# A change to a kernel

A Trainium2 kernel in Tile. Each change is traced through the code before it is run; then its result is given, and at the end why.

## The inputs

From the reference program:

~~~python
D_MODEL = 1024
BATCH = 1
SEQ = 512
DEPTH = 1
GRID_W = 64
N_MEM = 256
EPS = 1e-6
ATT_HEADS = 8
ATT_KV_HEADS = 2
ATT_HEAD_DIM = 64
ATT_WIDTH = ATT_HEADS * ATT_HEAD_DIM
KV_WIDTH = ATT_KV_HEADS * ATT_HEAD_DIM
ROPE_THETA = 10000.0
Q_BLOCK = 128
SGU_GROUPS = 4
SGU_WIDTH = 512
SGU_GROUP_CH = SGU_WIDTH // SGU_GROUPS
SGU_CHUNK = 128
IN_COLS = ATT_WIDTH + 2 * KV_WIDTH + 2 * SGU_WIDTH + 2 * D_MODEL
X_HEADS = 4
X_HEAD_DIM = 128
X_WIDTH = X_HEADS * X_HEAD_DIM
N_GROUPS = 4
EXPERTS_PER_GROUP = 4
N_EXPERTS = N_GROUPS * EXPERTS_PER_GROUP
TOP_K = 2
D_EXPERT = 512
kernel_name = "hybrid_gated_gqa_gmlp_hmoe_encoder"
_drawn_inputs = setup_inputs
def setup_inputs(seed: int = 0) -> dict:
    key = jax.random.key(seed)
    ks = iter(jax.random.split(key, 40))
    L = DEPTH
    f32 = jnp.float32
    def nrm(shape, scale):
        return jax.random.normal(next(ks), shape, f32) * scale
    def gain(shape):
        return 1.0 + 0.1 * jax.random.normal(next(ks), shape, f32)
    return {
        'x': nrm((BATCH, SEQ, D_MODEL), 1.0),
        'mem': nrm((BATCH, N_MEM, D_MODEL), 1.0),
        'g_mix': gain((L, D_MODEL)),
        'w_in': nrm((L, D_MODEL, IN_COLS), D_MODEL ** -0.5),
        'g_q': gain((L, ATT_HEAD_DIM)),
        'g_k': gain((L, ATT_HEAD_DIM)),
        'w_att_out': nrm((L, ATT_WIDTH, D_MODEL), ATT_WIDTH ** -0.5),
        'sgu_ln_g': gain((L, SGU_WIDTH)),
        'sgu_ln_b': nrm((L, SGU_WIDTH), 0.02),
        'w_s': nrm((L, SGU_GROUPS, SGU_CHUNK, SGU_CHUNK), 0.5 * SGU_CHUNK ** -0.5),
        'b_s': 1.0 + nrm((L, SGU_GROUPS, SGU_CHUNK), 0.1),
        'w_sgu_out': nrm((L, SGU_WIDTH, D_MODEL), SGU_WIDTH ** -0.5),
        'w_out': nrm((L, D_MODEL, D_MODEL), D_MODEL ** -0.5),
        'g_cross': gain((L, D_MODEL)),
        'g_mem': gain((L, D_MODEL)),
        'w_cq': nrm((L, D_MODEL, X_WIDTH), D_MODEL ** -0.5),
        'w_ckv': nrm((L, D_MODEL, 2 * X_WIDTH), D_MODEL ** -0.5),
        'w_co': nrm((L, X_WIDTH, D_MODEL), X_WIDTH ** -0.5),
        'g_moe': gain((L, D_MODEL)),
        'w_rg': nrm((L, D_MODEL, N_GROUPS), D_MODEL ** -0.5),
        'b_rg': nrm((L, N_GROUPS), 0.01),
        'w_re': nrm((L, D_MODEL, N_EXPERTS), D_MODEL ** -0.5),
        'b_re': nrm((L, N_EXPERTS), 0.01),
        'w_gate': nrm((L, N_EXPERTS, D_MODEL, D_EXPERT), D_MODEL ** -0.5),
        'w_up': nrm((L, N_EXPERTS, D_MODEL, D_EXPERT), D_MODEL ** -0.5),
        'w_down': nrm((L, N_EXPERTS, D_EXPERT, D_MODEL), D_EXPERT ** -0.5),
        'g_final': gain((D_MODEL,)),
    }
def setup_inputs(seed=0):
    import zlib
    import numpy as np
    out = dict(_drawn_inputs(seed))
    spreads = {}
    factors = {'g_q': 7.466,
     'g_k': 7.169,
     'sgu_ln_b': 6.183,
     'g_cross': 4.043,
     'b_rg': 20.104,
     'b_re': 12.583}
    for name, (base, spread) in spreads.items():
        noise = np.random.default_rng([zlib.crc32(name.encode()), seed]).standard_normal(out[name].shape)
        drawn = base * np.exp(spread * noise) if base else spread * noise
        out[name] = __import__('jax').numpy.asarray(drawn.astype(out[name].dtype))
    for name, factor in factors.items():
        out[name] = (out[name] * factor).astype(out[name].dtype)
    return out
~~~

## The kernel

This version passes the check below. Parts that the changes do not touch are left out, as marked.

~~~python
from contextlib import ExitStack
import concourse.bass as bass
import concourse.tile as tile
from concourse import mybir
from concourse._compat import with_exitstack
from concourse.masks import make_identity
F32 = mybir.dt.float32
F32R = mybir.dt.float32r
BF16 = mybir.dt.bfloat16
I32 = mybir.dt.int32
U32 = mybir.dt.uint32
AF = mybir.ActivationFunctionType
ALU = mybir.AluOpType
AX = mybir.AxisListType
PSUM = bass.MemoryType.PSUM
DRAM = bass.MemoryType.DRAM
P = 128
D = 1024
S = 512
NT = S // P
KT = D // P
EPS = 1e-6
NE = 16
NM = 256
# ... lines 25 to 30 stand in the diff
    V, A, G, T = nc.vector, nc.scalar, nc.gpsimd, nc.tensor
    L, R = "left", "right"
    def pool(name, bufs=1, **kw):
        return tc.tile_pool(name=name, bufs=bufs, **kw)
    const = ctx.enter_context(pool("const", side=L))
    sm = ctx.enter_context(pool("small", bufs=3, side=L))
    wpool = ctx.enter_context(pool("w", side=L))
    ps_ = ctx.enter_context(pool("ps", bufs=2, space=PSUM))
# ... lines 39 to 41 left out
    def bank(tag, name, shape=(P, 512), dt=F32):
        return ps_.tile(list(shape), dt, tag=tag, name=name)
    def bcast(dst, src, n, off=0):
        G.dma_start(dst, bass.AP(tensor=src.tensor, offset=src.offset + off, ap=[[0, P], [1, n]]))
    def halves(src, k):
        v = src.rearrange("p (k c) -> p k c", k=k // 2)
        return [v[:, i] for i in range(k // 2)]
    class Weights:
        def __init__(self):
            self.order, self.raw_free, self.hl_free = [], [], []
            self.raw, self.ready, self.slots = {}, {}, {}
            self.nd = self.ncv = 0
        def add_raw(self, pl, n, tag):
# ... lines 55 to 62 stand in the diff
                nc.sync.dma_start(r, src)
                self.raw[self.nd] = (r, (pl, tag))
                self.nd += 1
        def pump(self, n=1):
            for _ in range(n):
                self.issue()
# ... lines 69 to 71 left out
                src, name, k, onpool = self.order[c]
                r, slot = self.raw[c]
                pl, tag = self.hl_free.pop(0)
                h = pl.tile([P, 1024], F32R, tag="h" + tag, name=f"h{i}_{name}")
                l = pl.tile([P, 1024], F32R, tag="l" + tag, name=f"l{i}_{name}")
                rr = r[:, i * 1024:(i + 1) * 1024]
                A.activation(h, rr, AF.Copy)
                (G if onpool else V).tensor_tensor(l, rr, h, op=ALU.subtract)
                self.ready[c, i] = list(zip(halves(h, k), halves(l, k)))
                self.slots[c, i] = (pl, tag)
                if i:
                    del self.raw[c]
                    self.raw_free.append(slot)
                self.ncv += 1
            self.issue()
        def half(self, c, i):
            while (c, i) not in self.ready:
                n0 = self.ncv
                self.pump()
                assert self.ncv > n0, (c, i, self.order[c][1])
            return self.ready[c, i]
        def chunk(self, c):
            return self.half(c, 0) + self.half(c, 1)
        def done(self, c, i, n=1):
            self.hl_free.append(self.slots.pop((c, i)))
            del self.ready[c, i]
            self.pump(n)
        def done2(self, c, n=1):
# ... lines 100 to 109 stand in the diff
            W.order.append((we[e, j], f"e{e}_{j}", 4, j == POOLJ))
    for e in range(NE + 1):
        if e < NE:
            add_e(e, range(4))
        if e:
            add_e(e - 1, (4, 5))
    W.add_raw(wpool, 2, "rw")
    W.add_hl(wpool, 6, "b")
    xv = x.rearrange("(t p) d -> p t d", p=P)
    hpool_s = ExitStack()
    hpool = hpool_s.enter_context(pool("hT", side=R))
    hTH = hpool.tile([P, KT, S], F32R, name="hTH")
    hTL = hpool.tile([P, KT, S], F32R, name="hTL")
    mg_s = ExitStack()
    mg = mg_s.enter_context(pool("mg", side=L))
# ... lines 125 to 140 stand in the diff
    V.tensor_copy(identr, identf)
    def split(dst_h, dst_l, src):
        A.activation(dst_h, src, AF.Copy)
        V.tensor_tensor(dst_l, src, dst_h, op=ALU.subtract)
    def mm3(ps, terms, first=True, last=True):
        n = len(terms)
        for i, ((ah, al), (bh, bl)) in enumerate(terms):
# ... lines 148 to 170 stand in the diff
            T.transpose(pt[:, k, :], src[:, (g + k) * P:(g + k + 1) * P], identf)
        return pt
    def transposed(src, dh, dl, t, name):
# ... lines 174 to 253 stand in the diff
            for h in range(4):
                T.transpose(pq[:, h, :], qhl[t][:, g + h].rearrange("p a c -> p (a c)"), identr)
            A.activation(qst[:, g:g + 4, t * P:(t + 1) * P], pq, AF.Copy)
    jks = {0: norm(0)}
    transposed(jks[0], hTH, hTL, 0, "x0")
    W.pump(2)
    rope_tables()
    jks[1] = norm(1)
    W.pump(4)
    for t in range(NT):
# ... lines 264 to 281 stand in the diff
    def ln_consts():
        lnt["lg"] = ct("d", [P, 2, S], "lg")
        bcast(lnt["lg"].rearrange("p a c -> p (a c)"), lngb, 2 * S)
        lnt["bw"] = ct("d", [P, 2, 4, P], "bw")
        bcast(lnt["bw"][:, 0].rearrange("p a c -> p (a c)"), bs, 512)
        G.dma_start(lnt["bw"][:, 1], wsT)
    C_G = 0.7978845608028654 * 0.044715
    def gelu2(dst, ps, name):
        w = ct("pr", [P, dst.shape[-1]], f"gl_{name}")
        A.activation(w, ps, AF.Square)
        V.scalar_tensor_tensor(w, w, 1.0 / 0.044715, ps, op0=ALU.add, op1=ALU.mult)
        A.activation(w, w, AF.Tanh, scale=C_G)
# ... lines 294 to 300 stand in the diff
                    w = W.half(ch, i // 2)
                    mm3(ps, [((w[(2 * i + k) % 4][0][:, cc * P:(cc + 1) * P], w[(2 * i + k) % 4][1][:, cc * P:(cc + 1) * P]),
                              (hTH[:, 2 * i + k], hTL[:, 2 * i + k])) for k in range(2)], first=i == 0, last=i == 3)
                    if cc and i % 2:
                        W.done(ch, i // 2, 2)
                    if i == 3:
                        gelu2(uT[:, 2 * c + cc], ps, f"u{c}{cc}")
                    yield
    def sv_units():
        ln_consts()
# ... lines 311 to 317 stand in the diff
                    w = W.half(ch, i)
                    mm3(ps[:, :256], [(hsl(t, 4 * i + k), w[k]) for k in range(4)], first=i == 0, last=i == 1)
                    if t == NT - 1:
                        W.done(ch, i, 2)
                    if i:
                        gelu2(vgs[t // 2][:, t % 2, c * 256:(c + 1) * 256], ps[:, :256], f"v{c}{t}")
                    yield
                    if c and i:
                        ln(t)
    def ln(t):
        vg = vgs[t // 2][:, t % 2]
        st = sm.tile([P, 6], F32, tag="bst", name=f"bst{t}")
# ... lines 330 to 338 stand in the diff
    def vm(t):
        vg = vgs[t // 2][:, t % 2]
        pm = bank("F", f"vm{t}")
        for g in range(4):
            T.matmul(pm[:, g * P:(g + 1) * P], vg[:, g * P:(g + 1) * P], lnt["bw"][:, 1, g], start=True, stop=True)
        tm = ct("pr", [P, 4, P], f"tm{t}")
        V.tensor_tensor(tm, pm.rearrange("p (g c) -> p g c", g=4), lnt["bw"][:, 0], op=ALU.add)
        us = uT[:, :, t * P:(t + 1) * P]
        V.scalar_tensor_tensor(us, tm, 0.5, us, op0=ALU.mult, op1=ALU.mult)
    oT = at.tile([P, 4, S], F32, name="oT")
    sst, ptt = {}, {}
    def s_unit(u):
        h, t = divmod(u, NT)
        ps = bank("S", f"s{u}")
        qs = qst[:, h, t * P:(t + 1) * P]
        T.matmul(ps, qs, kst[:, h // 4, 0, :], start=True, stop=False)
        T.matmul(ps, qs, kst[:, h // 4, 1, :], start=False, stop=True)
        mx = sm.tile([P, 1], F32, tag="mx", name=f"mx{u}")
        V.tensor_reduce(mx, ps, axis=AX.X, op=ALU.max)
# ... lines 358 to 364 stand in the diff
        pr, sx = sst[u]
        rx = sm.tile([P, 1], F32, tag="rx", name=f"rx{u}")
        V.reciprocal(rx, sx)
        V.tensor_scalar(pr, pr, rx, None, op0=ALU.mult)
    def t_unit(u):
        j, tt = divmod(u, 2)
        if tt == 0:
            ptt[j] = (ct("c", [P, 4, 256], f"pth{j}", F32R), ct("c", [P, 4, 256], f"ptl{j}", F32R))
        pt = tr4(sst[u][0], 0, f"p{u}")
        s_ = slice(tt * P, (tt + 1) * P)
        split(ptt[j][0][:, :, s_], ptt[j][1][:, :, s_], pt)
    def pv_unit(j):
        h, hf = divmod(j, 2)
        po = bank("O", f"po{j}")
        for kt in range(4):
# ... lines 380 to 409 stand in the diff
        h_ = ct(tag, [P, 2, S], f"{name}h{i}", F32R)
        l_ = ct(tag, [P, 2, S], f"{name}l{i}", F32R)
        split(h_, l_, src[:, 2 * i:2 * i + 2])
        return [(h_[:, k], l_[:, k]) for k in range(2)]
# ... lines 414 to 458 stand in the diff
    xr = xp.tile([P, NT, D], F32, name="xr")
    cr_s = ExitStack()
    cr = cr_s.enter_context(pool("cross", side=R))
    for t in range(NT):
        G.dma_start(xr[:, t, :], xv[:, t, :])
    gmem = cr.tile([P, D], F32, tag="gain", name="gmem")
    bcast(gmem, gv, D, 2 * D)
    mT = cr.tile([P, 2, KT, NM], F32R, tag="D", name="mT")
    mj = []
    for t in range(2):
# ... lines 469 to 479 stand in the diff
    gx = {}
# ... lines 481 to 487 stand in the diff
                    if c == 0 or i == 0:
                        mm3(pso[t], [(mS[t][4 * c + 2 * i + k], w[k]) for k in range(2)],
                            first=c == 0 and i == 0, last=False)
                    else:
                        mm3(pso[t], [(mS[t][6 + k], w[k]) for k in range(2)], first=False)
                        xs = xr[:, t, n * 512:(n + 1) * 512]
# ... lines 494 to 503 stand in the diff
        V.scalar_tensor_tensor(jk, xr[:, t, :], rs, gx["c"], op0=ALU.mult, op1=ALU.mult)
        return jk
    mg_s.close()
    kvs = ExitStack()
    kv2 = kvs.enter_context(pool("kv2", side=R))
    raw2 = ctx.enter_context(pool("raw2", side=L))
    W.add_raw(raw2, 2, "rx")
# ... lines 511 to 517 stand in the diff
        mm3(ps[:, :NM], [((w[k][0][:, cs], w[k][1][:, cs]), (mT[:, 0, k], mT[:, 1, k])) for k in range(KT)])
        if cc:
            W.done2(ch)
        split(k2[:, 0, 2 * c + cc], k2[:, 1, 2 * c + cc], ps[:, :NM])
    hj = {0: h2(0)}
    k2u(0, 0)
# ... lines 524 to 526 left out
    hj[2] = h2(2)
    k2u(1, 0)
    transposed(hj[1], h2H, h2L, 1, "c1")
    hj[3] = h2(3)
    k2u(1, 1)
    transposed(hj[2], h2H, h2L, 2, "c2")
# ... lines 533 to 543 stand in the diff
        split(v2[:, 0, t], v2[:, 1, t], pv2[t])
    q2 = cr.tile([P, 2, 4, S], F32R, tag="q2", name="q2")
# ... lines 546 to 559 stand in the diff
        sl = slice(t * P, (t + 1) * P)
        ps = bank("S", f"s2{nm_}", (P, 2, NM))
        for j in range(2):
            h = 2 * hp + j
            mm3(ps[:, j], [((q2[:, 0, h, sl], q2[:, 1, h, sl]), (k2[:, 0, h], k2[:, 1, h]))])
        mx = sm.tile([P, 2], F32, tag="mx2", name=f"mx2{nm_}")
        V.tensor_reduce(mx, ps, axis=AX.X, op=ALU.max)
        V.tensor_scalar(mx, mx, -sc2, None, op0=ALU.mult)
        if hp == 0:
            s2t[t] = cr.tile([P, 4, NM], F32, tag="P2", bufs=2, name=f"p2{t}")
        p2 = s2t[t][:, 2 * hp:2 * hp + 2]
        sx = sm.tile([P, 2], F32, tag="sx2", name=f"sx2{nm_}")
        for j in range(2):
            A.activation(p2[:, j], ps[:, j], AF.Exp, bias=mx[:, j:j + 1], scale=sc2, accum_out=sx[:, j:j + 1])
# ... lines 574 to 576 left out
    def t2u(t, hp):
        hf, tt = divmod(t, 2)
        if tt == 0 and hp == 0:
            pt2[hf] = cr.tile([P, 2, 8, 256], F32R, tag="E", bufs=2, name=f"pt2{hf}")
        pb = bank("T", f"p2T{t}_{hp}", (P, 4, P))
# ... lines 582 to 586 left out
        split(pt2[hf][:, 0, g4, s_], pt2[hf][:, 1, g4, s_], pb)
    o2 = {}
    def pv2u(hf):
        if not o2:
            o2["t"] = cr.tile([P, 2, 4, S], F32R, tag="D", name="o2")
        sl = slice(hf * 256, (hf + 1) * 256)
        for h in range(4):
            ps = bank("O", f"o2{hf}_{h}")
            mm3(ps[:, :256], [((v2[:, 0, m, h * P:(h + 1) * P], v2[:, 1, m, h * P:(h + 1) * P]),
                               (pt2[hf][:, 0, 2 * h + m], pt2[hf][:, 1, 2 * h + m])) for m in range(2)])
            split(o2["t"][:, 0, h, sl], o2["t"][:, 1, h, sl], ps[:, :256])
    rtr = ctx.enter_context(pool("rtr", side=L))
    def rt_(shape, name, dt=F32):
        return rtr.tile(shape, dt, name=name)
    wrs = rt_([P, KT, P], "wrs")
    G.dma_start(wrs, wr)
    gcs = rt_([P, KT], "gcs")
    G.dma_start(gcs, gcol)
    brs = rt_([P, 20], "brs")
    bcast(brs, br, 20)
    gmoe = cr.tile([P, D], F32, tag="gain", name="gmoe")
    bcast(gmoe, gv, D, 3 * D)
    io16 = rt_([P, NE], "io16")
    G.iota(io16, pattern=[[1, NE]], base=-99, channel_multiplier=0, allow_small_or_imprecise_dtypes=True)
    io128 = rt_([P, P], "io128", BF16)
    G.iota(io128, pattern=[[1, P]], base=0, channel_multiplier=0, allow_small_or_imprecise_dtypes=True)
    pid = rt_([P, 1], "pid")
    G.iota(pid, pattern=[[0, 1]], base=0, channel_multiplier=1, allow_small_or_imprecise_dtypes=True)
    iof = rt_([P, P], "iof")
    G.iota(iof, pattern=[[1, P]], base=0, channel_multiplier=-1, allow_small_or_imprecise_dtypes=True)
    tri = rt_([P, P], "tri", BF16)
    ones = rt_([P, P], "ones", BF16)
    G.memset(ones, 1.0)
    vals = rt_([P, NT, NE, 4], "vals", BF16)
    G.tensor_copy(vals[:, :, :, 0], pid[:, :, None].to_broadcast([P, NT, NE]))
    for t in range(NT):
        G.memset(vals[:, t, :, 1], float(t * P))
    G.memset(vals[:, :, :, 2], 1.0)
    lgt = rt_([P, NT, 20], "lgt")
    h3d = dr.tile([S, D], F32, name="h3d")
    ybuf = dr.tile([2 * S, D], F32, name="ybuf")
# ... lines 628 to 642 left out
    s2u(3, 1)
    pv2u(0)
    V.tensor_scalar(tri, iof, 0.0, None, op0=ALU.is_gt)
    V.tensor_tensor(wrs, wrs, gcs[:, :, None].to_broadcast([P, KT, P]), op=ALU.mult)
    h3T, h3r = {}, {}
    def wco(t):
# ... lines 649 to 661 stand in the diff
        rs, jk = h3r[t]
        for g in range(0, KT, 4):
            pt = tr4(xr[:, t, :], g, f"h3{t}")
            A.activation(h3T["t"][:, t % 2, g:g + 4], pt, AF.Copy)
        pl = bank("F", f"lg{t}")
        for k in range(KT):
            T.matmul(pl[:, :P], h3T["t"][:, t % 2, k], wrs[:, k], start=k == 0, stop=k == KT - 1)
        V.scalar_tensor_tensor(lgt[:, t, :], pl[:, :20], rs, brs, op0=ALU.mult, op1=ALU.add)
        V.scalar_tensor_tensor(jk, xr[:, t, :], rs, gmoe, op0=ALU.mult, op1=ALU.mult)
        G.dma_start(h3d[t * P:(t + 1) * P, :], jk)
# ... lines 672 to 684 left out
    def bc16(ap):
        return ap[:, :, None].to_broadcast([P, NT, NE])
    iob = io16[:, None, :].to_broadcast([P, NT, NE])
    ig = io16[:, None, 0:4].to_broadcast([P, NT, 4])
    glog, elog = lgt[:, :, 0:4], lgt[:, :, 4:20]
    gm = rt_([P, NT], "gm")
    V.tensor_reduce(gm, glog, axis=AX.X, op=ALU.max)
    gmb = gm[:, :, None].to_broadcast([P, NT, 4])
    cg = rt_([P, NT, 4], "cg")
    V.tensor_tensor(cg, glog, gmb, op=ALU.is_ge)
    V.tensor_tensor(cg, cg, ig, op=ALU.mult)
    gi = rt_([P, NT], "gi")
    V.tensor_reduce(gi, cg, axis=AX.X, op=ALU.min)
    V.tensor_tensor(cg, ig, gi[:, :, None].to_broadcast([P, NT, 4]), op=ALU.is_equal)
    msk = rt_([P, NT, 4, 4], "msk")
    V.tensor_copy(msk, cg[:, :, :, None].to_broadcast([P, NT, 4, 4]))
    msk = msk.rearrange("p t g e -> p t (g e)")
    em = rt_([P, NT, NE], "em")
    V.tensor_tensor(em, elog, msk, op=ALU.mult)
    V.tensor_scalar(msk, msk, 1.0e38, -1.0e38, op0=ALU.mult, op1=ALU.add)
    V.tensor_tensor(em, em, msk, op=ALU.add)
    def top(src, name):
        m = rt_([P, NT], f"m{name}")
        V.tensor_reduce(m, src, axis=AX.X, op=ALU.max)
        c = rt_([P, NT, NE], f"c{name}")
        V.tensor_tensor(c, src, bc16(m), op=ALU.is_ge)
        V.tensor_tensor(c, c, iob, op=ALU.mult)
        i = rt_([P, NT], f"i{name}")
        V.tensor_reduce(i, c, axis=AX.X, op=ALU.min)
        V.tensor_tensor(c, iob, bc16(i), op=ALU.is_equal)
        return m, i, c
    m1, i1, oh1 = top(em, "1")
    V.scalar_tensor_tensor(em, oh1, -3.0e38, em, op0=ALU.mult, op1=ALU.add)
    m2, i2, oh2 = top(em, "2")
    M = rt_([P, NT, NE], "M", BF16)
    V.tensor_tensor(M, oh1, oh2, op=ALU.add)
    pp = bank("O", "pos")
    cnt = bank("S", "cnt")
    for t in range(NT):
        for t2 in range(t + 1):
            T.matmul(pp[:, t * NE:(t + 1) * NE], tri if t2 == t else ones, M[:, t2], start=t2 == 0, stop=t2 == t)
# ... lines 726 to 728 left out
    V.tensor_tensor(ihi, i1, i2, op=ALU.max)
    hi = rt_([P, NT, NE], "hi")
    V.tensor_tensor(hi, iob, bc16(ihi), op=ALU.is_equal)
    V.tensor_scalar(vals[:, :, :, 3], hi, 512.0, None, op0=ALU.mult)
    posm = rt_([P, NT, NE], "posm")
    V.scalar_tensor_tensor(posm, pp[:, :NT * NE].rearrange("p (t e) -> p t e", t=NT), 1.0, M, op0=ALU.add, op1=ALU.mult)
    V.tensor_scalar(posm, posm, -1.0, None, op0=ALU.add)
# ... lines 736 to 738 left out
    mo = ctx.enter_context(pool("moe", bufs=2, side=R))
    raw3 = ctx.enter_context(pool("raw3", side=R))
    W.add_raw(raw3, 6, "ry")
    NXE = 2
    xes = []
    for i in range(NXE):
        t = mo.tile([P, D], F32, bufs=1, name=f"xe{i}")
        G.memset(t, 0.0)
        xes.append(t)
    scat = []
    def ids(name, pos_t, val_t, xe):
# ... lines 750 to 752 left out
        pi = bank("T", f"ids_{name}")
        for t in range(NT):
            T.matmul(pi[:, :4], oh[:, t], val_t(t), start=t == 0, stop=t == NT - 1)
        c4 = sm.tile([P, 4], F32, tag="c4", name=f"c4_{name}")
        V.tensor_copy(c4, pi[:, :4])
        f = sm.tile([P, 3], F32, tag="f3", name=f"f3_{name}")
        V.tensor_scalar(f[:, 0:1], c4[:, 2:3], -BIGI, BIGI, op0=ALU.mult, op1=ALU.add)
        V.scalar_tensor_tensor(f[:, 1:2], c4[:, 0:1], c4[:, 1:2], f[:, 0:1], op0=ALU.add, op1=ALU.add)
        V.tensor_tensor(f[:, 2:3], f[:, 1:2], c4[:, 3:4], op=ALU.add)
        ix = sm.tile([P, 2], I32, tag="ix", bufs=5, name=f"ix_{name}")
        V.tensor_copy(ix, f[:, 1:3])
        G.indirect_dma_start(out=xe, out_offset=None, in_=h3d,
                             in_offset=bass.IndirectOffsetOnAxis(ap=ix[:, 0:1], axis=0),
                             bounds_check=S - 1, oob_is_err=False)
        return ix
    def xtr(name, xe):
        xh = mo.tile([P, KT, P], F32R, tag="xh", name=f"xh_{name}")
        xl = mo.tile([P, KT, P], F32R, tag="xl", name=f"xl_{name}")
        transposed(xe, xh, xl, 0, f"xt_{name}")
        return xh, xl
    def htr(name, g):
        hh = mo.tile([P, 4, P], F32R, tag="hh", bufs=1, name=f"hh_{name}")
        hl = mo.tile([P, 4, P], F32R, tag="hl", bufs=1, name=f"hl_{name}")
        split(hh, hl, tr4(g, 0, f"h_{name}"))
        return hh, hl
    def proj(ps, st, k0, w, first, last):
        mm3(ps, [((st[0][:, k0 + k], st[1][:, k0 + k]), w[k]) for k in range(len(w))], first=first, last=last)
    def scatter(name, y, ix):
        return G.indirect_dma_start(out=ybuf, out_offset=bass.IndirectOffsetOnAxis(ap=ix[:, 1:2], axis=0),
                                    in_=y, in_offset=None, bounds_check=2 * S - 1, oob_is_err=False)
# ... lines 783 to 787 left out
    W.pump(4)
# ... lines 789 to 794 left out
    def combine_weights():
        V.tensor_tensor(eg, glog, gmb, op=ALU.subtract)
        V.tensor_tensor(d, m2, m1, op=ALU.subtract)
        A.activation(eg, eg, AF.Exp)
        A.activation(d, d, AF.Exp)
        V.tensor_reduce(gval, eg, axis=AX.X, op=ALU.add)
        V.reciprocal(gval, gval)
        den = rt_([P, NT], "den")
        V.tensor_scalar(den, d, 1.0, None, op0=ALU.add)
        V.reciprocal(den, den)
        w1 = rt_([P, NT], "w1")
        V.tensor_tensor(w1, gval, den, op=ALU.mult)
        w2 = rt_([P, NT], "w2")
        V.tensor_tensor(w2, w1, d, op=ALU.mult)
        lt = rt_([P, NT], "lt")
        V.tensor_tensor(lt, i1, i2, op=ALU.is_lt)
        gt = rt_([P, NT], "gt")
        V.tensor_scalar(gt, lt, -1.0, 1.0, op0=ALU.mult, op1=ALU.add)
        tq = rt_([P, NT], "tq")
        V.tensor_tensor(wlo, w1, lt, op=ALU.mult)
        V.tensor_tensor(tq, w2, gt, op=ALU.mult)
        V.tensor_tensor(wlo, wlo, tq, op=ALU.add)
        V.tensor_tensor(whi, w1, gt, op=ALU.mult)
        V.tensor_tensor(tq, w2, lt, op=ALU.mult)
        V.tensor_tensor(whi, whi, tq, op=ALU.add)
    cmaxi = rt_([P, 1], "cmaxi", I32)
# ... lines 821 to 823 left out
    def overflow_tables():
        V.tensor_reduce(cmax, cnt[:, :NE], axis=AX.X, op=ALU.max)
        V.tensor_copy(cmaxi, cmax)
        pse = rt_([P, NE, NT], "pse")
        G.tensor_copy(pse, posm.rearrange("p t e -> p e t"))
        vse = rt_([P, NE, NT, 4], "vse", BF16)
        G.tensor_copy(vse, vals.rearrange("p t e c -> p e t c"))
        G.dma_start(posd.rearrange("e p t -> p e t"), pse)
        G.dma_start(vald.rearrange("e p c -> p e c"), vse.rearrange("p e t c -> p e (t c)"))
    ybanks = {}
    def expert_period(e):
        if e < NE:
            gp, up = bank("S", f"g_e{e}"), bank("O", f"u_e{e}")
            for j in range(4):
                c = cid[e, j]
                for i in range(2):
                    w = W.half(c, i)
                    proj(gp if j < 2 else up, xT[e], 4 * (j % 2) + 2 * i, w, j % 2 == 0 and i == 0, j % 2 == 1 and i == 1)
                    W.done(c, i)
# ... lines 843 to 913 left out
    for t in range(NT):
# ... lines 915 to 918 left out
        jk = mo.tile([P, D], F32, tag="y", name=f"fj{t}")
        rs = rms_scale(xr[:, t, :], jk, f"fin{t}")
        V.scalar_tensor_tensor(jk, xr[:, t, :], rs, gfin, op0=ALU.mult, op1=ALU.mult)
        nc.sync.dma_start(ov[:, t, :], jk)
def layouts(i):
# ... lines 924 to 935 left out
    su, sv = w_in[:, 768:1280], w_in[:, 1280:1792]
# ... lines 937 to 939 left out
    ch = [flat(np.concatenate([wk, w_in[:, 640:768]], 1))]
# ... lines 941 to 943 left out
    for cp in range(4):
# ... lines 945 to 968 left out
    tabs = np.stack([np.concatenate([cos, cos], 1), np.concatenate([-sin, sin], 1)])
# ... lines 970 to 981 left out
def kernel(**inputs):
# ... lines 983 to 988 left out
    for name in _INS:
        a = _np.ascontiguousarray(lay[name])
        arrays[f"in_{name}_dram"] = a
        args.append(nc.dram_tensor(f"in_{name}_dram", a.shape, mybir.dt.from_np(a.dtype), kind="ExternalInput").ap())
    args.append(nc.dram_tensor("out_0_dram", (1, S, D), F32, kind="ExternalOutput").ap()[0])
# ... lines 994 to 997 left out
~~~

## The check

Each version is built for the chip and then run in the instruction-level simulator with its race detector on. The run must end, and the outputs must be finite and agree with the reference within bounds. A version can fail by a data race, a semaphore race, a deadlock, NaN or inf, wrong values, a read of memory that it has not written, or a refusal by the build. The simulator fills memory that was never written with NaN and refuses most reads of bytes that still belong to an earlier tile. Tile gives a tile its slot at its first write; tiles of one tag take their slots in the order in which the code first writes them, while other ready work may be reordered; a deadlock over slots is found when the kernel is built.

## Change 1, to the kernel above

~~~diff
--- before.py
+++ after.py
@@ -25,6 +25,10 @@
 BIGI = 65536.0
 NCH = 6
 POOLJ = 3
+RSQ_MAGIC = float(0x5F3759DF - 2 ** 31)
+FILL_RATE = 1.5
+NTH = 6
+NPP = 3
 @with_exitstack
 def encoder(ctx, tc, x, mem, wf, we, wr, br, gv, gcol, gqk, rope, lngb, wsT, bs, out):
     nc = tc.nc
@@ -55,8 +59,9 @@
             self.raw_free += [(pl, f"{tag}{i}") for i in range(n)]
         def add_hl(self, pl, n, tag):
             self.hl_free += [(pl, f"{tag}{i}") for i in range(n)]
-        def issue(self):
-            while self.nd < len(self.order) and self.raw_free:
+        def issue(self, n=99):
+            while self.nd < len(self.order) and self.raw_free and n > 0:
+                n -= 1
                 pl, tag = self.raw_free.pop(0)
                 src, name, k, onpool = self.order[self.nd]
                 r = pl.tile([P, 2048], F32, tag=tag, name=f"r_{name}")
@@ -100,10 +105,16 @@
             self.done(c, 0, n)
             self.done(c, 1, n)
     W = Weights()
+    cid = {}
+    names = ["kv", "q0", "q1", "su0", "su1", "sv0", "sv1"]
+    names += [f"{n}{cp}" for cp in range(4) for n in "aby"]
+    names += ["wo00", "wo01", "wo10", "wo11", "k20", "k21", "v20", "v21", "cq0", "cq1", "co0", "co1"]
     ks = [8, 4, 4, 8, 8, 8, 8] + [16] * 12 + [4] * 4 + [8, 8, 4, 4, 8, 8, 4, 4]
-    for i, k in enumerate(ks):
-        W.order.append((wf[i], f"f{i}", k, False))
-    cid = {}
+    order = names[:7] + ["a0", "b0", "a1", "y0", "b1", "y1", "a2", "b2", "y2", "a3", "b3", "y3"] + names[19:]
+    for n in order:
+        i = names.index(n)
+        cid[n] = len(W.order)
+        W.order.append((wf[i], n, ks[i], False))
     def add_e(e, js):
         for j in js:
             cid[e, j] = len(W.order)
@@ -125,16 +136,16 @@
     at_s = ExitStack()
     at = at_s.enter_context(pool("att", side=R))
     def ct(tag, shape, name, dt=F32):
-        return at.tile(shape, dt, tag=tag, bufs={"c": 4, "d": 4, "pr": 4}[tag], name=name)
-    xts = []
-    for t in range(2):
-        xt = ct("d", [P, D], f"xt{t}")
-        nc.sync.dma_start(xt, xv[:, t, :])
-        xts.append(xt)
-        if t == 0:
-            W.issue()
-            gmix = at.tile([P, D], F32, tag="gm", name="gmix")
-            bcast(gmix, gv, D)
+        return at.tile(shape, dt, tag=tag, bufs={"c": 4, "d": 4, "pr": 3}[tag], name=name)
+    xts = [ct("d", [P, D], f"xt{t}") for t in range(NT)]
+    nc.sync.dma_start(xts[0], xv[:, 0, :])
+    gmix = ct("c", [P, D], "gmix")
+    bcast(gmix, gv, D)
+    for t in range(1, NT):
+        if t < 3:
+            W.issue(1)
+        nc.sync.dma_start(xts[t], xv[:, t, :])
+    W.issue()
     identf = const.tile([P, P], F32, name="identf")
     make_identity(nc, identf)
     identr = const.tile([P, P], F32R, name="identr")
@@ -148,23 +159,34 @@
             T.matmul(ps, ah, bh, start=first and i == 0, stop=False)
             T.matmul(ps, ah, bl, start=False, stop=False)
             T.matmul(ps, al, bh, start=False, stop=last and i == n - 1)
-    def rsqrt(v, n, name):
+    def rsqrt_core(v0, n, name):
+        v1 = sm.tile([P, n], F32, tag=f"rsv{n}", name=f"v1_{name}")
         y = sm.tile([P, n], F32, tag=f"rsy{n}", name=f"y_{name}")
         t = sm.tile([P, n], F32, tag=f"rst{n}", name=f"t_{name}")
-        V.tensor_scalar(y.bitcast(U32), v.bitcast(U32), 1, None, op0=ALU.logical_shift_right)
-        V.tensor_scalar(y.bitcast(I32), y.bitcast(I32), -1, 0x5F3759DF, op0=ALU.mult, op1=ALU.add)
-        for _ in range(3):
-            V.tensor_tensor(t, y, y, op=ALU.mult)
-            V.tensor_tensor(t, t, v, op=ALU.mult)
-            V.tensor_scalar(t, t, -0.5, 1.5, op0=ALU.mult, op1=ALU.add)
-            V.tensor_tensor(y, y, t, op=ALU.mult)
+        p = sm.tile([P, n], F32, tag=f"rsp{n}", name=f"p_{name}")
+        def sq(v):
+            if n == 1:
+                V.tensor_scalar(t, y, y, v, op0=ALU.mult, op1=ALU.mult)
+            else:
+                V.tensor_tensor(t, y, y, op=ALU.mult)
+                V.tensor_tensor(t, t, v, op=ALU.mult)
+        V.tensor_scalar(y.bitcast(I32), v0.bitcast(I32), -0.5, RSQ_MAGIC, op0=ALU.mult, op1=ALU.add)
+        V.tensor_scalar(v1, v0, 9.0 / 64.0, None, op0=ALU.mult)
+        sq(v0)
+        V.scalar_tensor_tensor(p, t, -10.0 / 3.0, t, op0=ALU.add, op1=ALU.mult)
+        V.scalar_tensor_tensor(y, p, 5.0, y, op0=ALU.add, op1=ALU.mult)
+        sq(v1)
+        V.scalar_tensor_tensor(y, t, -3.0, y, op0=ALU.add, op1=ALU.mult)
         return y
+    RS0 = 256.0 / 9.0
+    def rsqrt(src, mul, add, n, name):
+        v0 = sm.tile([P, n], F32, tag=f"rsu{n}", name=f"v0_{name}")
+        V.tensor_scalar(v0, src, mul * RS0, add * RS0, op0=ALU.mult, op1=ALU.add)
+        return rsqrt_core(v0, n, name)
     def rms_scale(src, junk, name):
         ss = sm.tile([P, 1], F32, tag="ss", name=f"ss_{name}")
         A.activation(junk, src, AF.Square, accum_out=ss)
-        v = sm.tile([P, 1], F32, tag="ms", name=f"ms_{name}")
-        V.tensor_scalar(v, ss, 1.0 / D, EPS, op0=ALU.mult, op1=ALU.add)
-        return rsqrt(v, 1, name)
+        return rsqrt(ss, 1.0 / D, EPS, 1, name)
     def tr4(src, g, name):
         pt = bank("T", f"pt{g}_{name}", (P, 4, P))
         for k in range(4):
@@ -174,80 +196,80 @@
         for g in range(0, KT, 4):
             pt = tr4(src, g, name)
             split(dh[:, g:g + 4, t * P:(t + 1) * P], dl[:, g:g + 4, t * P:(t + 1) * P], pt)
-    tabs = ct("c", [P, 2, NT, 64], "tabs")
+    tabs = at.tile([P, 2, NT, 64], F32, tag="th", bufs=NTH, name="tabs")
     G.dma_start(tabs, rope)
-    gqks = ct("c", [P, 4, 64], "gqks")
+    gqks = at.tile([P, 4, 64], F32, tag="th", bufs=NTH, name="gqks")
     bcast(gqks.rearrange("p a c -> p (a c)"), gqk, 256)
-    rtab = ct("c", [P, 4, NT, 64], "rtab")
+    rtab = [at.tile([P, 2, NT, 64], F32, tag="th", bufs=NTH, name=f"rtab{i}") for i in range(2)]
     def rope_tables():
         for i in range(4):
-            G.tensor_tensor(rtab[:, i], tabs[:, i % 2], gqks[:, i:i + 1, :].to_broadcast([P, NT, 64]), op=ALU.mult)
+            G.tensor_tensor(rtab[i // 2][:, i % 2], tabs[:, i % 2], gqks[:, i:i + 1, :].to_broadcast([P, NT, 64]), op=ALU.mult)
     qst = mg.tile([P, 8, S], F32R, tag="m1", name="qst")
     kst = mg.tile([P, 2, 3, S], F32R, tag="m2", name="kst")
-    def rope_apply(src, nh, t, i0, name):
-        cc, sn = rtab[:, i0], rtab[:, i0 + 1]
+    def rope_mul(src, nh, t, i0, name):
+        cc, sn = rtab[i0 // 2][:, 0], rtab[i0 // 2][:, 1]
         o = ct("pr", [P, nh, 64], f"ro_{name}")
         u = ct("pr", [P, nh, 64], f"ru_{name}")
-        s3 = src.rearrange("p (h c) -> p h c", c=64)
-        V.tensor_tensor(o, s3, cc[:, t:t + 1, :].to_broadcast([P, nh, 64]), op=ALU.mult)
-        V.tensor_tensor(u[:, :, 0:32], s3[:, :, 32:64], sn[:, t:t + 1, 0:32].to_broadcast([P, nh, 32]), op=ALU.mult)
-        V.tensor_tensor(u[:, :, 32:64], s3[:, :, 0:32], sn[:, t:t + 1, 32:64].to_broadcast([P, nh, 32]), op=ALU.mult)
-        V.tensor_tensor(o, o, u, op=ALU.add)
-        return o
-    def head_rstd(src, nh, scale2, name):
-        j = ct("pr", [P, nh, 64], f"hj_{name}")
-        A.activation(j, src.rearrange("p (h c) -> p h c", c=64), AF.Square)
-        s = sm.tile([P, nh], F32, tag=f"hs{nh}", name=f"hs_{name}")
-        V.tensor_reduce(s, j, axis=AX.X, op=ALU.add)
-        V.tensor_scalar(s, s, scale2 / 64.0, scale2 * EPS, op0=ALU.mult, op1=ALU.add)
-        return rsqrt(s, nh, name)
+        V.tensor_tensor(o, src, cc[:, t:t + 1, :].to_broadcast([P, nh, 64]), op=ALU.mult)
+        V.tensor_tensor(u[:, :, 0:32], src[:, :, 32:64], sn[:, t:t + 1, 0:32].to_broadcast([P, nh, 32]), op=ALU.mult)
+        V.tensor_tensor(u[:, :, 32:64], src[:, :, 0:32], sn[:, t:t + 1, 32:64].to_broadcast([P, nh, 32]), op=ALU.mult)
+        return o, u
     def hsl(t, k):
         return hTH[:, k, t * P:(t + 1) * P], hTL[:, k, t * P:(t + 1) * P]
     def norm(t):
-        if t >= len(xts):
-            xt = ct("d", [P, D], f"xt{t}")
-            nc.sync.dma_start(xt, xv[:, t, :])
-            xts.append(xt)
-        jk = ct("d", [P, D], f"jk{t}")
+        jk = ct("c", [P, D], f"jk{t}")
         rs = rms_scale(xts[t], jk, f"x{t}")
         V.scalar_tensor_tensor(jk, xts[t], rs, gmix, op0=ALU.mult, op1=ALU.mult)
         return jk
-    kvp, qp, khl, qhl, qsc = {}, {}, {}, {}, {}
+    qp, kc, khl, qhl, qsc = {}, {}, {}, {}, {}
     def kv(t):
-        w = W.chunk(0)
-        kvp[t] = bank("F", f"kv{t}")
-        mm3(kvp[t][:, :256], [(hsl(t, k), w[k]) for k in range(KT)])
-    def q(t):
-        w = W.chunk(1) + W.chunk(2)
-        qp[t] = bank("O", f"q{t}")
-        mm3(qp[t], [(hsl(t, k), w[k]) for k in range(KT)])
-    def kchain(t):
-        ps = kvp[t]
+        w = W.chunk(cid["kv"])
+        ps = bank("F", f"kv{t}")
+        mm3(ps[:, :256], [(hsl(t, k), w[k]) for k in range(KT)])
+        kc[t] = at.tile([P, P], F32, tag="pp", bufs=NPP, name=f"kc{t}")
+        A.activation(kc[t], ps[:, 0:128], AF.Copy)
         split(kst[:, :, 2, t * P:t * P + 64], kst[:, :, 2, t * P + 64:(t + 1) * P],
               ps[:, 128:256].rearrange("p (g c) -> p g c", g=2))
-        rk = head_rstd(ps[:, 0:128], 2, 1.0, f"k{t}")
-        kr = rope_apply(ps[:, 0:128], 2, t, 2, f"k{t}")
-        V.tensor_tensor(kr, kr, rk[:, :, None].to_broadcast([P, 2, 64]), op=ALU.mult)
+    def q(t):
+        w = W.chunk(cid["q0"]) + W.chunk(cid["q1"])
+        qp[t] = bank("OS"[t // 2], f"q{t}")
+        mm3(qp[t], [(hsl(t, k), w[k]) for k in range(KT)])
+    def qkchain(t):
+        k3 = kc[t].rearrange("p (h c) -> p h c", c=64)
+        q3 = qp[t].rearrange("p (h c) -> p h c", c=64)
+        jk = at.tile([P, 2, 64], F32, tag="pp", bufs=NPP, name=f"hjk{t}")
+        A.activation(jk, k3, AF.Square)
+        jq = ct("c", [P, 8, 64], f"hjq{t}")
+        A.activation(jq, q3, AF.Square)
+        s = sm.tile([P, 10], F32, tag="hs", name=f"hs{t}")
+        ko, ku = rope_mul(k3, 2, t, 2, f"k{t}")
+        qo, qu = rope_mul(q3, 8, t, 0, f"q{t}")
+        V.tensor_reduce(s[:, 8:10], jk, axis=AX.X, op=ALU.add)
+        V.tensor_reduce(s[:, 0:8], jq, axis=AX.X, op=ALU.add)
+        G.tensor_tensor(qo, qo, qu, op=ALU.add)
+        v0 = sm.tile([P, 10], F32, tag="rsu10", name=f"v0_h{t}")
+        V.tensor_scalar(v0[:, 0:8], s[:, 0:8], RS0, 64.0 * EPS * RS0, op0=ALU.mult, op1=ALU.add)
+        V.tensor_scalar(v0[:, 8:10], s[:, 8:10], RS0 / 64.0, EPS * RS0, op0=ALU.mult, op1=ALU.add)
+        V.tensor_tensor(ko, ko, ku, op=ALU.add)
+        r = rsqrt_core(v0, 10, f"h{t}")
+        qsc[t] = const.tile([P, 8], F32, name=f"qsc{t}")
+        V.tensor_copy(qsc[t], r[:, 0:8])
+        V.tensor_tensor(ko, ko, r[:, 8:10, None].to_broadcast([P, 2, 64]), op=ALU.mult)
         kh = at.tile([P, 2, 2, 64], F32R, tag="kh", name=f"kh{t}")
         kl = at.tile([P, 2, 2, 64], F32R, tag="kl", name=f"kl{t}")
-        krb = kr[:, :, None, :].to_broadcast([P, 2, 2, 64])
+        krb = ko[:, :, None, :].to_broadcast([P, 2, 2, 64])
         V.tensor_copy(kh, krb)
         V.tensor_tensor(kl, krb, kh, op=ALU.subtract)
         khl[t] = (kh, kl)
+        o = ct("d", [P, 8, 2, 64], f"qhl{t}", F32R)
+        split(o[:, :, 0], o[:, :, 1], qo)
+        qhl[t] = o
     def ktr(t):
         pk = bank("T", f"pk{t}", (P, 4, P), F32R)
         for g in range(2):
             for a in range(2):
                 T.transpose(pk[:, 2 * a + g, :], khl[t][a][:, g].rearrange("p a c -> p (a c)"), identr)
         A.activation(kst[:, :, 0:2, t * P:(t + 1) * P], pk.rearrange("p (a g) c -> p g a c", a=2), AF.Copy)
-    def qchain(t):
-        qsc[t] = const.tile([P, 8], F32, name=f"qsc{t}")
-        rq = head_rstd(qp[t], 8, 64.0, f"q{t}")
-        V.tensor_copy(qsc[t], rq)
-        qr = rope_apply(qp[t], 8, t, 0, f"q{t}")
-        o = ct("c", [P, 8, 2, 64], f"qhl{t}", F32R)
-        split(o[:, :, 0], o[:, :, 1], qr)
-        qhl[t] = o
     def qtr(t):
         for g in range(0, 8, 4):
             pq = bank("T", f"pq{t}_{g}", (P, 4, P), F32R)
@@ -264,18 +286,15 @@
         kv(t)
         if t + 1 < NT:
             transposed(jks[t + 1], hTH, hTL, t + 1, f"x{t + 1}")
+        if t == NT - 1:
+            W.done2(cid["kv"])
+        q(t)
         if t + 2 < NT:
             jks[t + 2] = norm(t + 2)
-        kchain(t)
-        if t == NT - 1:
-            W.done2(0)
-        q(t)
         if t:
-            qtr(t - 1)
-        qchain(t)
-        ktr(t)
-    W.done2(1)
-    W.done2(2)
+            qkchain(t - 1)
+    W.done2(cid["q0"])
+    W.done2(cid["q1"])
     uT = at.tile([P, 4, S], F32, name="uT")
     vgs = {}
     lnt = {}
@@ -294,7 +313,7 @@
         V.scalar_tensor_tensor(dst, w, 1.0, ps, op0=ALU.add, op1=ALU.mult)
     def su_units():
         for c in range(2):
-            ch = 3 + c
+            ch = cid[f"su{c}"]
             for cc in range(2):
                 ps = bank("F", f"su{c}_{cc}")
                 for i in range(4):
@@ -311,7 +330,7 @@
         for j in range(2):
             vgs[j] = ct("d", [P, 2, S], f"vg{j}")
         for c in range(2):
-            ch = 5 + c
+            ch = cid[f"sv{c}"]
             for t in range(NT):
                 ps = bank("F", f"sv{c}_{t}")
                 for i in range(2):
@@ -330,9 +349,7 @@
         V.bn_stats(st, vg)
         mv = sm.tile([P, 2], F32, tag="bmv", name=f"bmv{t}")
         V.bn_aggr(mv, st)
-        vr = sm.tile([P, 1], F32, tag="bvr", name=f"bvr{t}")
-        V.tensor_scalar(vr, mv[:, 1:2], 4.0 * EPS, None, op0=ALU.add)
-        rs = rsqrt(vr, 1, f"ln{t}")
+        rs = rsqrt(mv[:, 1:2], 1.0, 4.0 * EPS, 1, f"ln{t}")
         V.tensor_scalar(vg, vg, mv[:, 0:1], rs, op0=ALU.subtract, op1=ALU.mult)
         G.tensor_tensor(vg, vg, lnt["lg"][:, 0], op=ALU.mult)
         G.tensor_tensor(vg, vg, lnt["lg"][:, 1], op=ALU.add)
@@ -358,7 +375,7 @@
         nm = sm.tile([P, 1], F32, tag="nm", name=f"nm{u}")
         V.tensor_scalar(nm, mx, qsc[t][:, h:h + 1], -1.0, op0=ALU.mult, op1=ALU.mult)
         sx = sm.tile([P, 1], F32, tag="sx", name=f"sx{u}")
-        pr = at.tile([P, S], F32, tag="pp", bufs=3, name=f"p{u}")
+        pr = at.tile([P, S], F32, tag="pp", bufs=NPP, name=f"p{u}")
         A.activation(pr, ps, AF.Exp, bias=nm, scale=qsc[t][:, h:h + 1], accum_out=sx)
         sst[u] = (pr, sx)
     def n_unit(u):
@@ -380,30 +397,59 @@
             vv = kst[:, h // 4, 2, kt * P:(kt + 1) * P]
             T.matmul(po[:, :256], vv, ptt[j][0][:, kt], start=kt == 0, stop=False)
             T.matmul(po[:, :256], vv, ptt[j][1][:, kt], start=False, stop=kt == 3)
-        ou = at.tile([64, 256], F32, tag="ou", bufs=2, name=f"ou{j}")
+        ou = at.tile([64, 256], F32, tag="ou", bufs=1, name=f"ou{j}")
         A.activation(ou, po[64:128, :256], AF.Copy)
         r0 = (h % 2) * 64
         V.tensor_tensor(oT[r0:r0 + 64, h // 2, hf * 256:(hf + 1) * 256], po[0:64, :256], ou, op=ALU.add)
+    gates = {}
+    hS = [(hTH[:, k], hTL[:, k]) for k in range(KT)]
+    def gate_units(cts):
+        for ct_ in cts:
+            ch = cid[f"{'ab'[ct_ % 2]}{ct_ // 2}"]
+            for gi in range(2):
+                w = W.half(ch, gi)
+                ps = bank("F", f"g{gi}_{ct_}")
+                for i in range(4):
+                    mm3(ps, [(w[2 * i + k], hS[2 * i + k]) for k in range(2)], first=i == 0, last=i == 3)
+                    if i == 3:
+                        W.done(ch, gi)
+                        th = at.tile([P, S], F32, tag="th", bufs=NTH, name=f"th{gi}_{ct_}")
+                        A.activation(th, ps, AF.Tanh, scale=0.5)
+                        gates[ct_, gi] = th
+                    yield
     def chain(*gs):
         for g in gs:
             yield from g
     NU = 8 * NT
-    fill = chain(su_units(), sv_units())
-    for _ in range(2):
-        next(fill)
-    qtr(NT - 1)
-    for _ in range(2):
-        next(fill)
+    fill = chain(su_units(), sv_units(), gate_units(range(3)))
+    nf = 0
+    def run_fill(target):
+        nonlocal nf
+        while nf < target:
+            nf += 1
+            next(fill, None)
+    run_fill(2)
+    qkchain(NT - 1)
+    for t in range(NT):
+        run_fill(3 + t)
+        ktr(t)
+        qtr(t)
+    vms = list(range(NT))
+    nf0 = nf
     for sl in range(NU + 5):
+        if 1 <= sl <= NU:
+            n_unit(sl - 1)
         if sl < NU:
             s_unit(sl)
-        next(fill, None)
-        if 1 <= sl <= NU:
-            n_unit(sl - 1)
+        run_fill(nf0 + int((sl + 1) * FILL_RATE))
+        if vms and nf >= 36 + 2 * vms[0]:
+            vm(vms.pop(0))
         if 2 <= sl < NU + 2:
             t_unit(sl - 2)
         if sl >= 4 and sl % 2 == 0 and (sl - 4) // 2 < NU // 2:
             pv_unit((sl - 4) // 2)
+    for t in vms:
+        vm(t)
     for _ in fill:
         pass
     def pairsplit(tag, src, i, name):
@@ -414,45 +460,31 @@
     mgH = mg.tile([P, KT, S], F32R, tag="m1", name="mgH")
     mgL = mg.tile([P, KT, S], F32R, tag="m2", name="mgL")
     hS = [(hTH[:, k], hTL[:, k]) for k in range(KT)]
-    oS, sS = [], []
-    gates = {}
-    def gate(cp, j, gi):
-        ct_ = 2 * cp + j
-        ch = 7 + 3 * cp + j
-        w = W.half(ch, gi)
-        ps = bank("F", f"g{gi}_{ct_}")
-        mm3(ps, [(w[k], hS[k]) for k in range(KT)])
-        W.done(ch, gi)
-        th = ct("pr", [P, S], f"th{gi}_{ct_}")
-        A.activation(th, ps, AF.Tanh, scale=0.5)
-        gates[ct_, gi] = th
     def yproj(cp, j, gi, src):
         ct_ = 2 * cp + j
-        w = W.half(9 + 3 * cp, j)
+        ch = cid[f"y{cp}"]
+        w = W.half(ch, j)
         ps = bank("SO"[gi], f"y{gi}_{ct_}")
         mm3(ps, [(w[4 * gi + k], src[k]) for k in range(4)])
         th = gates[ct_, gi]
         V.scalar_tensor_tensor(th, th, 1.0, ps, op0=ALU.add, op1=ALU.mult)
         if gi:
-            W.done(9 + 3 * cp, j)
+            W.done(ch, j)
             a = gates[ct_, 0]
             V.tensor_tensor(a, a, th, op=ALU.add)
             A.activation(mgH[:, ct_], a, AF.Copy, scale=0.5)
             V.scalar_tensor_tensor(mgL[:, ct_], a, 0.5, mgH[:, ct_], op0=ALU.mult, op1=ALU.subtract)
-    for t in range(NT):
-        vm(t)
-        gate(0, t // 2, t % 2)
-        if t == 1:
-            oS += pairsplit("c", oT, 0, "oS") + pairsplit("c", oT, 1, "oS")
-    sS += pairsplit("d", uT, 0, "sS") + pairsplit("d", uT, 1, "sS")
-    for cp in range(4):
-        if cp:
-            for j in range(2):
-                for gi in range(2):
-                    gate(cp, j, gi)
+    def yp(cp):
         for j in range(2):
             yproj(cp, j, 0, oS)
             yproj(cp, j, 1, sS)
+    sS = pairsplit("d", uT, 0, "sS") + pairsplit("d", uT, 1, "sS")
+    oS = pairsplit("c", oT, 0, "oS") + pairsplit("c", oT, 1, "oS")
+    yp(0)
+    for cp in range(1, 4):
+        for _ in gate_units((3,) if cp == 1 else (2 * cp, 2 * cp + 1)):
+            pass
+        yp(cp)
     at_s.close()
     hpool_s.close()
     xp = ctx.enter_context(pool("xr", side=R))
@@ -469,11 +501,14 @@
         mt = cr.tile([P, D], F32, tag="P2", bufs=2, name=f"mt{t}")
         G.dma_start(mt, mem[t * P:(t + 1) * P, :])
         mj.append(mt)
-    def memprep(t):
-        jk = cr.tile([P, D], F32, tag="q2", bufs=1, name=f"mj{t}")
+    mjn = {}
+    def memnorm(t):
+        if t == 0:
+            mjn["t"] = cr.tile([P, 2, D], F32, tag="q2", bufs=1, name="mjn")
+        jk = mjn["t"][:, t]
         rs = rms_scale(mj[t], jk, f"m{t}")
         V.scalar_tensor_tensor(jk, mj[t], rs, gmem, op0=ALU.mult, op1=ALU.mult)
-        transposed(jk, mT[:, 0], mT[:, 1], t, f"m{t}")
+        mjn[t] = jk
     h2H = cr.tile([P, KT, S], F32R, tag="E", bufs=2, name="h2H")
     h2L = cr.tile([P, KT, S], F32R, tag="E", bufs=2, name="h2L")
     mS = [[(mgH[:, k, t * P:(t + 1) * P], mgL[:, k, t * P:(t + 1) * P]) for k in range(KT)] for t in range(NT)]
@@ -481,7 +516,7 @@
     for n in range(2):
         pso = [bank("SO"[t // 2], f"wo{n}_{t}") for t in range(NT)]
         for c in range(2):
-            ch = 19 + 2 * n + c
+            ch = cid[f"wo{n}{c}"]
             for i in range(2):
                 w = W.half(ch, i)
                 for t in range(NT):
@@ -494,10 +529,12 @@
                         V.tensor_tensor(xs, pso[t], xs, op=ALU.add)
                 W.done(ch, i)
             if n == 0:
-                memprep(c)
-                if c:
-                    gx["c"] = cr.tile([P, D], F32, tag="gain", name="gcross")
-                    bcast(gx["c"], gv, D, D)
+                memnorm(c)
+            elif c == 0:
+                for t in range(2):
+                    transposed(mjn[t], mT[:, 0], mT[:, 1], t, f"m{t}")
+                gx["c"] = cr.tile([P, D], F32, tag="gain", name="gcross")
+                bcast(gx["c"], gv, D, D)
     def h2(t):
         jk = cr.tile([P, D], F32, tag="P2", bufs=2, name=f"xj{t}")
         rs = rms_scale(xr[:, t, :], jk, f"c{t}")
@@ -511,7 +548,7 @@
     k2 = kv2.tile([P, 2, 4, NM], F32R, name="k2")
     v2 = kv2.tile([P, 2, 2, S], F32R, name="v2")
     def k2u(c, cc):
-        ch = 23 + c
+        ch = cid[f"k2{c}"]
         w = W.chunk(ch)
         ps = bank("F", f"k2{c}_{cc}")
         cs = slice(cc * P, (cc + 1) * P)
@@ -533,11 +570,11 @@
     pv2 = [bank("F", f"v2{t}") for t in range(2)]
     for c in range(2):
         for i in range(2):
-            w = W.half(25 + c, i)
+            w = W.half(cid[f"v2{c}"], i)
             for t in range(2):
                 mm3(pv2[t], [((mT[:, 0, 4 * c + 2 * i + k, t * P:(t + 1) * P], mT[:, 1, 4 * c + 2 * i + k, t * P:(t + 1) * P]),
                               w[k]) for k in range(2)], first=c == 0 and i == 0, last=c == 1 and i == 1)
-            W.done(25 + c, i)
+            W.done(cid[f"v2{c}"], i)
         if c == 0:
             transposed(hj[3], h2H, h2L, 3, "c3")
     for t in range(2):
@@ -546,14 +583,14 @@
     sc2 = 128.0 ** -0.5
     def q2u(c, hf):
         sl = slice(hf * 256, (hf + 1) * 256)
-        w = W.chunk(27 + c)
+        w = W.chunk(cid[f"cq{c}"])
         for cc in range(2):
             ps = bank("SO"[cc], f"q2{hf}_{c}{cc}")
             cs = slice(cc * P, (cc + 1) * P)
             mm3(ps[:, :256], [((w[k][0][:, cs], w[k][1][:, cs]), (h2H[:, k, sl], h2L[:, k, sl])) for k in range(KT)])
             split(q2[:, 0, 2 * c + cc, sl], q2[:, 1, 2 * c + cc, sl], ps[:, :256])
         if hf:
-            W.done2(27 + c)
+            W.done2(cid[f"cq{c}"])
     s2t, pt2 = {}, {}
     def s2u(t, hp):
         nm_ = f"{t}_{hp}"
@@ -649,13 +686,13 @@
         if t == 0:
             h3T["t"] = cr.tile([P, 2, KT, P], F32, tag="q2", name="h3T")
         for n in range(2):
-            w = W.chunk(29 + n)
+            w = W.chunk(cid[f"co{n}"])
             ps = bank("SO"[n], f"wc{t}_{n}")
             mm3(ps, [((o2["t"][:, 0, k, t * P:(t + 1) * P], o2["t"][:, 1, k, t * P:(t + 1) * P]), w[k]) for k in range(4)])
             xs = xr[:, t, n * 512:(n + 1) * 512]
             V.tensor_tensor(xs, ps, xs, op=ALU.add)
             if t == NT - 1:
-                W.done2(29 + n)
+                W.done2(cid[f"co{n}"])
         jk = cr.tile([P, D], F32, tag="P2", bufs=2, name=f"h3{t}")
         h3r[t] = (rms_scale(xr[:, t, :], jk, f"h3{t}"), jk)
     def rlog(t):
~~~

### Trace

1. The diff in order.
 - Constants RSQ_MAGIC, FILL_RATE, NTH=6, NPP=3.
 - `issue(n)`; chunks named through `cid`, with a new order.
 - Tag "pr" 4 to 3; all four x tiles in "d"; gmix moved to "c".
 - rsqrt rewritten, with new small tags.
 - tabs, gqks and rtab moved to "th"; kc and hjk in "pp".
 - `kchain`/`qchain` merged into `qkchain`; q banks "OS"[t//2]; all `ktr`/`qtr` after the loop.
 - `ou` 2 to 1; gates placed in the fill; vm inside the attention loop.
 - yproj loop rearranged; `memnorm` split from its transposes; numeric chunk ids replaced by `cid`.

2. Chunk naming. `names` holds 7+12+12=31 entries and `ks` 7+12+4+8=31. `names.index` gives a0=7, b0=8, y0=9, a1=10, wo00=19, k20=23, v20=25, cq0=27, co0=29, the old `7+3*cp+j`, `9+3*cp`, `19+2*n+c` and so on. Data and k agree.
 Do consumers follow the new order? `gate_units(range(3))` takes a0, b0, a1; `yp(0)` y0; `(3,)` b1; then y1; a2, b2, y2; a3, b3, y3. This equals `order`, so `half` never needs a chunk behind an unconsumed one.
 kv plus q0 plus q1 hold 2+4=6 halves, exactly the six hl slots, and nothing else is wanted until `W.done2(cid["kv"])`.
 The raw slots are two and `W.issue(1)` runs twice, so the last `W.issue()` finds none free.

3. rsqrt arithmetic. RSQ_MAGIC = 1597463007-2147483648 = -550020641. `-0.5*bits + RSQ_MAGIC` gives the usual guess with the sign bit set. For bits in (0, 2.14e9) the result lies above -1.63e9, inside int32. Do float immediates on int32 data work? The Trainium skill's DVE scalar-operand page says that an instruction immediate is fp32 whatever the other dtype; rounding to 24 bits costs a guess nothing.
 With v0=v·256/9, y0≈-(3/16)v^-½ and t≈1: p=-7/3, p+5=8/3, y=-½v^-½. Then v1=4v, t=1, and (1-3)·y=+v^-½. A 3.4% first error becomes about 1e-4 and then about 1.5e-8. Sign and accuracy hold.
 For n=1 both pointer scalars are fp32. Scale and EPS: q `RS0, 64*EPS*RS0`, k `RS0/64, EPS*RS0`, ln `1.0, 4*EPS`; each equals the old expression.

4. "d" and "c" slots. "d": xt0..3 fill four. qhl0 in trip t=1 needs xt0, whose readers are in `norm(0)`; qhl3 needs xt3, read in trip 1. Then lg, bw, vg0, vg1 start at fill unit 17, after all `qtr` (nf=6). sS follows all vm. "c": gmix, jk0, jk1, jk2; jk3 takes jk0's slot (transposed before the loop), hjq0 takes jk1's. Later hjq and ptt replace finished tiles. Neither tag shows a forward wait.

5. "pr" with three slots. `rope_mul` twice writes ro_k, ru_k, ro_q, ru_q: a fourth tile while ko and ku are still needed later in the code. Does ru_q wait for itself? `V.tensor_tensor(ko, ko, ku, op=ALU.add)` needs only ko and ku, so it is ready work and may run ahead; it releases ku. Even ko's own release needs r, from jq and jk reductions, none of them reading qu. No cycle.

6. "kh" and "kl" have no bufs, so one slot each, yet `qkchain(1)` writes kh1 before `ktr(0)` appears. Following `ktr(0)`: its transposes need kh0, kl0, identr and pk0 in tag "T". Earlier "T" tiles are the x0..x3 transposes, needing only norms and splits. None needs kh1. So `ktr(0)` is ready and can go ahead, releasing kh0.
 Middle: kh2 waits for `ktr(1)`; pk1 follows pq0_0 and pq0_4, which need qhl0, written from qo0. Last: kh3 waits for `ktr(2)`, behind pq1, which needs qhl1 from qo1/qu1.
 qo1 needs "pr" slots: ko1 is held until kl1, which waits on `ktr(0)`, already free of trip 1; ku1 is released by its add. The first gelu "pr" tile comes after ru_q3. Nothing closes a circle; the order is only forced.

7. "pp": kc0, kc1, hjk0, kc2, hjk1, kc3, hjk2, hjk3. kc2 needs kc0, released by Square and `rope_mul` of `qkchain(0)`. Then p{u}: p3 needs p0, last read by `t_unit(0)` at sl=2. Closed. "th": tabs, gqks, rtab0, rtab1, then six gate tiles; rope tables are dead by then. All six are live until `yp(0)`, which frees four before `gate_units((3,))` wants two.

8. PSUM. q0, q1 occupy "O" and q2, q3 "S"; s0 follows `qkchain(2)` and `qkchain(3)`. kv leaves "F" within `kv`. Rope products read one PSUM input; `G.tensor_tensor(qo, qo, qu)` touches SBUF only. vm beside an open gate group has its own "F" bank of two, so no accumulation bits are shared.

9. Fill counts. su 16 units, sv 16, gates 24. `ln(t)` runs at nf=27+2t; vm(t) needs nf≥36+2t, so vg and uT are ready. nf0=6, and sl=36 would target 61≥56; `next(fill, None)` absorbs the end. `n_unit(sl-1)` before `s_unit(sl)` reads an entry set the trip before.

10. Space, in bytes at attention: w 65536; hT 32768; mg 32768; att: c 16384, d 16384, pr 6144, th 12288, pp 6144, kh/kl 2048, ou 1024, uT and oT 16384 = 76800. Sum 207872; const 1152 gives 209024. Small: visible one-value tags at 32 B×3 and the six 10-wide tags at 64 B×3, with ix and an assumed rx2, about 2944: 211968. The SBUF page gives about 208 KiB usable, 212992. About 1 KiB is left; left-out small tiles could eat into it, but the printed lines fit. Later phases grow by only about 672 bytes.

11. Memory preparation. mjn is 8 KiB in "q2" (16 KiB slot); its transposes at n=1, c=0 precede q2. gmem's last read in `memnorm(1)` precedes gcross in the one "gain" slot. mT is complete before `k2u`.

12. Weighing. No wrong value, unwritten read or slot cycle was found. The riskiest new access is kh1's write into the only "kh" slot; it closes because `ktr(0)` needs only kh0, kl0 and an earlier "T" slot. The remaining doubts are that reordering and the thin SBUF margin. A pass is expected.

Verdict before the run: it passes the check (chance of passing: 82 in 100).

### Result

The version deadlocked.

~~~text
DeadlockException: Deadlock detected!
Tile r_sv0_558 (needed by I-559, InstDMACopy from kernel.py::68) is waiting for a slot of tag 'rw1' of pool 'w' (bufs=1); all of that tag's slots are held by r_su0_181.
Tile ru_q0_374 (needed by I-376, InstTensorTensor from kernel.py::214) is waiting for a slot of tag 'pr' of pool 'att' (bufs=3); all of that tag's slots are held by ro_k0_368, ro_q0_373, ru_k0_369.
If the tiles on a line above must be live at the same time, raise bufs= for their tag or give some of them another tag.
  line 1031, in kernel: with tile.TileContext(nc) as tc:
~~~

## Trying a fix

The second line of the message says that `ru_q0` waits for tag 'pr' (bufs=3), held by `ro_k0`, `ru_k0` and `ro_q0`. `qkchain` calls `rope_mul` for k and then for q, four tiles in all, before `V.tensor_tensor(ko, ko, ku, op=ALU.add)`, the last use of `ku`. The wait and its release are both Vector work, the release later in the code; the run shows that it did not overtake. Lowering "pr" to 3 beside the merged chain set this off. `r_sv0` waiting on `r_su0` is likely a consequence, since that conversion also uses Vector. A release must precede each slot's next write: moving the add costs no space, unlike a fourth slot. Single-slot "kh" and "kl" have the same slip: `kh1` is written before `ktr(0)` appears. Each `ktr` therefore goes before the next chain.

~~~diff
--- before.py
+++ after.py
@@ -244,4 +244,5 @@
         s = sm.tile([P, 10], F32, tag="hs", name=f"hs{t}")
         ko, ku = rope_mul(k3, 2, t, 2, f"k{t}")
+        V.tensor_tensor(ko, ko, ku, op=ALU.add)
         qo, qu = rope_mul(q3, 8, t, 0, f"q{t}")
         V.tensor_reduce(s[:, 8:10], jk, axis=AX.X, op=ALU.add)
@@ -251,5 +252,4 @@
         V.tensor_scalar(v0[:, 0:8], s[:, 0:8], RS0, 64.0 * EPS * RS0, op0=ALU.mult, op1=ALU.add)
         V.tensor_scalar(v0[:, 8:10], s[:, 8:10], RS0 / 64.0, EPS * RS0, op0=ALU.mult, op1=ALU.add)
-        V.tensor_tensor(ko, ko, ku, op=ALU.add)
         r = rsqrt_core(v0, 10, f"h{t}")
         qsc[t] = const.tile([P, 8], F32, name=f"qsc{t}")
@@ -292,4 +292,6 @@
         if t + 2 < NT:
             jks[t + 2] = norm(t + 2)
+        if t > 1:
+            ktr(t - 2)
         if t:
             qkchain(t - 1)
@@ -430,8 +432,10 @@
             next(fill, None)
     run_fill(2)
+    ktr(NT - 2)
     qkchain(NT - 1)
     for t in range(NT):
         run_fill(3 + t)
-        ktr(t)
+        if t == NT - 1:
+            ktr(t)
         qtr(t)
     vms = list(range(NT))
~~~

After the k add only `ro_k` and the q pair are live, three tiles for three slots, and each `kh`/`kl` pair has been transposed before the next is written. Every `ktr` still runs once, before the first `s_unit`. No tile, byte or rounding is added. What remains is a fault hidden behind this one: the estimated margin of about 1 KiB in SBUF, or a wait in left-out weight code. A pass is likely. Chance of passing: 82 in 100.

The patched version passed the check.

The run confirms that the patched version builds and agrees with the reference; it was not run on a chip. The patch cures the fault for the check and gives up the placement of `ktr(0)` to `ktr(2)` after every chain: `ktr(0)` and `ktr(1)` now stand in the loop, and `ktr(2)` after it but before `qkchain(3)`. No run tested the moved add or the `ktr` hunks alone, so a fault in "kh" and "kl" is not proven. "A release must precede each slot's next write" is too strong: a release on another engine may stand later in the code.

## Why change 1 failed

The rule that decides the case is the count in code order, which `tc.manual_schedule()` (in a left-out line) fixes on each engine: the tiles of a tag that are first written before their last readers may not outnumber its slots when those readers all stand behind the blocked write on its engine or depend on work that does. Under `tc.manual_schedule()` Vector work keeps its written order, so the k add could not be moved ahead; the message shows that it was not, since `ru_k0`, whose last reader it is, still holds its slot.

Before the change, `rope_apply` did its add at once, and `kchain` had ended before `qchain` began, with four slots for the tag.

On a chip. The build stops while the instructions are being ordered, so no program exists and nothing reaches a chip.

The trace in hindsight. Step 5 went wrong. It counted the four tiles correctly, then closed on "it is ready work and may run ahead". The add cannot pass a blocked first write on the Vector engine, whose written order `tc.manual_schedule()` fixes.

Step 6 used a similar argument for kh1, whose slot is released only by `ktr(0)`, placed after the loop and after fill units. Its "the order is only forced" was therefore unproved. The release there is Tensor work and the waiting write is Vector work, so the failure does not show that this place would deadlock too. The patched version removes the question by placing `ktr(0)` before `qkchain(1)`, and the next two likewise; no run kept the old placement with the add moved.

Step 12 named that place as the riskiest access but closed it the same way.

To carry over. When a change lowers a tag's slots or moves a tile's last reader later, go through the tag's first writes in code order and count, at each, the new tile and the earlier tiles that still have a reader to come. If that exceeds the slots and, under `tc.manual_schedule()`, each of those readers stands behind the blocked write on its engine or depends on work that does, the build deadlocks.
